# A change to a kernel

A Trainium2 kernel in raw Bass. Each change is traced through the code before it is run; then its result is given, and at the end why.

## The inputs

From the reference program:

~~~python
D_MODEL = 1024
BATCH = 1
SEQ = 256
DEPTH = 2
GRID_W = 64
CTX_LEN = 256
EPS = 1e-6
ROPE_THETA = 10000.0
NEG = -1e30
HEAD_DIM = 64
BLOCK = 128
WINDOW = 128
FOURIER_DIM = D_MODEL // 2
FOURIER_GROUPS = 4
FOURIER_GROUP_DIM = FOURIER_DIM // FOURIER_GROUPS
WIN_HEADS = (D_MODEL // 2) // HEAD_DIM
WIN_KV_HEADS = WIN_HEADS // 4
MIX_IN_DIM = FOURIER_DIM + (WIN_HEADS + 2 * WIN_KV_HEADS) * HEAD_DIM
DIFF_HEADS = D_MODEL // (2 * HEAD_DIM)
FFN_DIM = 2816
N_EXPERTS = 8
TOP_K = 2
EXPERT_DIM = 7 * D_MODEL // 2
kernel_name = "hybrid_fourier_window_diffattn_moe_dit"
_drawn_inputs = setup_inputs
def setup_inputs(seed: int = 0) -> dict:
    key = jax.random.key(seed)
    ks = jax.random.split(key, 20)
    n_even = (DEPTH + 1) // 2
    n_odd = DEPTH // 2
    f32 = jnp.float32
    def w(k, shape, fan_in, gain=1.0):
        return jax.random.normal(k, shape, f32) * (gain * fan_in ** -0.5)
    return {
        "x": jax.random.normal(ks[0], (BATCH, SEQ, D_MODEL), f32),
        "c": jax.random.normal(ks[1], (BATCH, D_MODEL), f32),
        "ctx": jax.random.normal(ks[2], (BATCH, CTX_LEN, D_MODEL), f32),
        "c_ctx": jax.random.normal(ks[3], (D_MODEL,), f32),
        "ada_w": w(ks[4], (DEPTH, D_MODEL, 6 * D_MODEL), D_MODEL, 0.5),
        "ada_b": 0.01 * jax.random.normal(ks[5], (DEPTH, 6 * D_MODEL), f32),
        "norm_g": 1.0 + 0.01 * jax.random.normal(ks[6], (DEPTH, 4, D_MODEL), f32),
        "mix_in_w": w(ks[7], (n_even, D_MODEL, MIX_IN_DIM), D_MODEL),
        "mix_out_w": w(ks[8], (n_even, D_MODEL, D_MODEL), D_MODEL),
        "win_sink": 0.5 * jax.random.normal(ks[9], (n_even, WIN_HEADS), f32),
        "diff_qkv_w": w(ks[10], (n_odd, D_MODEL, 3 * D_MODEL), D_MODEL),
        "diff_out_w": w(ks[11], (n_odd, D_MODEL, D_MODEL), D_MODEL),
        "diff_lambda": 0.1 * jax.random.normal(ks[12], (n_odd, 4, HEAD_DIM), f32),
        "diff_subln_g": 1.0 + 0.01 * jax.random.normal(ks[13], (n_odd, 2 * HEAD_DIM), f32),
        "ffn_in_w": w(ks[14], (n_even, D_MODEL, 2 * FFN_DIM), D_MODEL),
        "ffn_out_w": w(ks[15], (n_even, FFN_DIM, D_MODEL), FFN_DIM),
        "router_w": w(ks[16], (n_odd, D_MODEL, N_EXPERTS), D_MODEL),
        "expert_in_w": w(ks[17], (n_odd, N_EXPERTS, D_MODEL, 2 * EXPERT_DIM), D_MODEL),
        "expert_out_w": w(ks[18], (n_odd, N_EXPERTS, EXPERT_DIM, D_MODEL), EXPERT_DIM),
    }
def setup_inputs(seed=0):
    import zlib
    import numpy as np
    out = dict(_drawn_inputs(seed))
    spreads = {}
    factors = {'norm_g': 3.357, 'win_sink': 64.0, 'diff_subln_g': 26.904}
    for name, (base, spread) in spreads.items():
        noise = np.random.default_rng([zlib.crc32(name.encode()), seed]).standard_normal(out[name].shape)
        drawn = base * np.exp(spread * noise) if base else spread * noise
        out[name] = __import__('jax').numpy.asarray(drawn.astype(out[name].dtype))
    for name, factor in factors.items():
        out[name] = (out[name] * factor).astype(out[name].dtype)
    return out
~~~

## The kernel

This version passes the check below. Parts that the changes do not touch are left out, as marked.

~~~python
from contextlib import ExitStack
import math
import numpy as np
import concourse.bass as bass
from concourse import mybir
F32 = mybir.dt.float32
F32R = mybir.dt.float32r
I32 = mybir.dt.int32
ACT = mybir.ActivationFunctionType
ALU = mybir.AluOpType
AX_X = mybir.AxisListType.X
P = 128
D = 1024
DK = D // P
SEQ = 256
TILES = 4
XT = 2
# ... lines 18 to 26 left out
SMALL = 64
N_SMALL = 2
STEPS = 4
# ... lines 30 to 34 left out
RAW = 6
SPL = 3
BLK = 2048
# ... lines 38 to 47 left out
def step_blocks(kind, s_, ahead=0):
    return [(kind, s_, b, ahead) for b in range(WIDTH[s_] // (128 if kind == "in" else 256))]
HEAD = step_blocks("in", 0)
LAST = []
# ... lines 52 to 54 left out
LAST = LAST + step_blocks("out", STEPS - 1)
EB = len(CYCLE)
ROUND = HEAD + CYCLE * (NE - 1) + LAST
# ... lines 58 to 69 left out
T_ID, T_TRI, T_ROPE, T_DFT = 0, 128, 384, 576
T_MOE = T_DFT + 1280
T_ALL = T_MOE + 128 * 3 + 16
def constant_tables():
# ... lines 74 to 79 left out
    for tile in range(XT):
        tok = tile * P + r
        for axis, pos in enumerate((tok // 64, tok % 64)):
            ang = (pos[:, None].astype(np.float32) * inv[None, :]).astype(np.float64)
            at = T_ROPE + tile * 32 + axis * 16
# ... lines 85 to 101 left out
def backbone(nc, x, c, ctx_in, c_ctx, ada_w, ada_b, norm_g, mix_in_w, mix_out_w, win_sink, diff_qkv_w,
# ... lines 103 to 107 left out
    RES = sb("residual", [P, TILES, D])
    WRAW = sb("w_raw", [P, RAW, BLK])
# ... lines 110 to 119 left out
    RSTD = sb("rstd", [P, 16])
# ... lines 121 to 135 left out
    LG = sb("logits", [P, 10, XT, NE])
    G9 = sb("gates", [P, XT, NE + 1])
    GCUR = sb("cur_gate", [P, XT, 1])
    PA = sb("pos_assign", [P, NE + 1, 2, XT])
    CUR = sb("cur_pa", [P, 2, XT])
# ... lines 141 to 144 left out
    WHI, WLO, HT, WORK, MODB, T2 = area(("w_hi", [P, SPL, BLK], F32R), ("w_lo", [P, SPL, BLK], F32R),
# ... lines 146 to 150 left out
    _, POST2 = area(("pad_p", [P, W0 - 4096], F32), ("post2", [P, 4, D], F32))
    (WMOE, HTE, YS, PTR, YACC, ONEHOT, SIL) = area(
        ("w_moe", [P, 2 * SPL, BLK], F32), ("h_te", [P, DK, CAP], F32), ("y_split", [P, 2, D], F32R),
        ("onehot_t", [P, 2 * P], F32R), ("y_acc", [P, XT, D], F32), ("onehot", [P, XT, CAP], F32),
        ("silu_g", [P, 768], F32))
    _, HN = area(("pad_b", [P, W0 + 12288], F32), ("h_nat", [P, XT, D], F32))
    _, HTF = area(("pad_c", [P, W0 + 4096], F32), ("h_tf", [P, DK, 256], F32))
    TM = RES[:, 2, 0:400]
    ACTN = RES[:, 3, 0:768]
    def act_split(part, k):
        return ASP[:, part, k, :] if k < 2 else HT[:, part, (k - 2) % 8, :]
# ... lines 162 to 169 left out
    F_N = work(0, TILES, 512)
    V0 = work(2048, TILES, P)
# ... lines 172 to 177 left out
    K_N = work(6144, TILES, P)
    ROT0 = work(6656, 512)
    QROT = work(10496, 512)
    Q_N = work(7168, TILES, 512)
    ACTF = work(0, FFN // P, 512)
    SILF = work(11264, 2, 512)
    V1 = work(0, TILES, D)
    QT1 = work(4096, DK, 256)
    KT1 = work(6144, DK, 512)
    NAT = work(10240, TILES, 512)
    OA = work(10240, XT, D)
    ROT1 = MODB[:, 0:512]
    XN = {0: work(5120, TILES, D), 1: work(0, TILES, D), 2: work(4096, TILES, D)}
    TF = {0: work(0, 2, 512), 1: work(4096, 2, 512), 2: work(8192, 2, 512)}
    JUNK0 = work(1024, D)
    POST = {0: (work(5120, 2, D), work(7168, D), work(8192, D), work(9216, D)),
            1: (work(0, 2, D), work(2048, D), work(11264, D), work(3072, D)),
            2: (POST2[:, 0:1, :], POST2[:, 1, :], POST2[:, 2, :], POST2[:, 3, :]),
            3: (work(0, 1, D), work(1024, D), work(2048, D), work(3072, D))}
    SCB, SHB, NGB = work(0, D), work(1024, D), work(2048, D)
# ... lines 198 to 205 left out
    mod = nc.dram_tensor("mod_scratch", [2, 2, 6 * D], F32, kind="Internal").ap()
    ps = stack.enter_context(nc.psum_tensor("ps", [P, 8, 512], F32))
    def sem(name):
        return stack.enter_context(nc.semaphore(name))
    rows_in = [sem(f"rows_in{i}") for i in range(3)]
    mod_stored = [sem(f"mod_stored{i}") for i in range(GROUPS)]
    bias_in = [sem(f"bias_in{i}") for i in range(2)]
    landed = [sem(f"landed{i}") for i in range(RAW)]
    w_landed = [sem(f"w_landed{i}") for i in range(RING)]
# ... lines 215 to 220 stand in the diff
    rope_in = sem("rope_in")
    crow_in = sem("crow_in")
    small_in = sem("small_in")
    gate_in = sem("gate_in")
# ... lines 225 to 240 left out
    rstd_ready = sem("rstd_ready")
    xn_ready = sem("xn_ready")
    norm_tr = sem("norm_tr")
    tf_ready = sem("tf_ready")
# ... lines 245 to 312 left out
    def rows256(w, k0):
        return [(w[k0 * P:(k0 + 2) * P, 0:D].rearrange("(k p) n -> p k n", p=P), (2, D), 0, P)]
# ... lines 315 to 334 left out
    for n in range(2):
        blocks += [cols512(diff_out_w[0], 4 * h, 512 * n) for h in range(2)]
    assert len(blocks) == B_MOE
    def slot_view(slot, dims, p0, pn):
        v = WRAW[p0:p0 + pn, slot, :]
# ... lines 340 to 347 stand in the diff
    raw_order += [("ada", a) for a in range(44, 48)] + [("w", B_DOUT + 2), ("w", B_DOUT + 3)]
    assert len(raw_order) == N_RAW
    slot_w, land_w, slot_a, land_a, total = {}, {}, {}, {}, [0] * RAW
    for n, (kind, i) in enumerate(raw_order):
        s = n % RAW
        total[s] += 16 * (len(blocks[i]) if kind == "w" else 1)
        if kind == "w":
            slot_w[i], land_w[i] = s, total[s]
# ... lines 356 to 359 left out
    def ring(n):
# ... lines 361 to 363 left out
        if r < 2 + RAW:
            return WRAW[:, (N_RAW + r - 2) % RAW, :]
# ... lines 366 to 383 left out
    def _(sp):
# ... lines 385 to 387 left out
        for t in range(XT):
            sp.dma_start(RES[:, t, :], x[0, t * P:(t + 1) * P, :]).then_inc(x_in, 16)
        for n, (kind, i) in enumerate(raw_order):
            if n >= RAW:
                was, j = raw_order[n - RAW]
                if was == "w":
                    sp.wait_ge(lo_done, j + 1)
                else:
                    sp.wait_ge(ada_used, j + 1)
            slot = n % RAW
            if kind == "ada":
                sp.dma_start(WRAW[:, slot, :], ada_block(i)).then_inc(landed[slot], 16)
# ... lines 400 to 406 stand in the diff
                sp.dma_start(T2[:, 0:448], tables[:, T_TRI:T_TRI + 448]).then_inc(tab_in, 16)
                sp.dma_start(DFT, tables[:, T_DFT:T_DFT + 1280]).then_inc(tab_in, 16)
                sp.dma_start(SINK[:], win_sink.broadcast_to([P, 8])).then_inc(tab_in, 16)
                sp.dma_start(GSUB[:, 0:1], diff_subln_g.rearrange("a p -> p a")).then_inc(small_in, 16)
                sp.dma_start(RW[:], router_w[0].rearrange("(k p) e -> p k e", p=P)).then_inc(small_in, 16)
        def fetch(e, n, order=None):
            kind, s_, b, ahead = ROUND[n]
            w, done = moe_view(n), w_landed[n % RING]
            e = e + ahead if ahead else e
# ... lines 416 to 419 left out
            elif kind == "out":
                rows = expert_out_w[0, e, 1024 * s_ + 256 * b:1024 * s_ + 256 * b + 256, :]
                sp.dma_start(w, rows.rearrange("(j p) n -> p j n", p=P)).then_inc(done, 16)
            elif s_ < STEPS - 1:
# ... lines 424 to 432 left out
        def experts(rnd):
            if rnd == 0:
                sp.wait_ge(scores, U0 + U1)
                for n in range(RING):
                    if 2 <= n < 2 + RAW:
                        was, j = raw_order[N_RAW - RAW + n - 2]
                        if was == "w":
                            sp.wait_ge(lo_done, j + 1)
                        else:
                            sp.wait_ge(ada_used, j + 1)
                    elif n == 2 + RAW:
# ... lines 444 to 471 left out
        for t in range(XT):
            sp.wait_ge(fin_rdy, t + 1)
            sp.dma_start(out[0, t * P:(t + 1) * P, :], RES[:, t, :]).then_inc(out_done, 16)
        sp.wait_ge(out_done, 16 * XT)
    @block.gpsimd
    def _(pool):
        def bias(g):
            for c_ in range(4):
                at = 2048 * (g % 3) + 512 * c_
                src = ada_b[g // 3:g // 3 + 1, at:at + 512].broadcast_to([2, 512])
                pool.dma_start(MT[32 * c_:32 * c_ + 2, g % 2, :], src).then_inc(bias_in[g % 2], 16)
        def store(g):
            pool.wait_ge(ada_out, g + 1)
            for c_ in range(4):
                at = 2048 * (g % 3) + 512 * c_
                pool.dma_start(mod[g // 3, :, at:at + 512],
                               MT[32 * c_:32 * c_ + 2, g % 2, :]).then_inc(mod_stored[g], 16)
        def mod_rows(s):
# ... lines 490 to 496 left out
            for st in range(2):
                src = mod[layer, st, piece * D:(piece + 2) * D].rearrange("(k p) -> k p", p=P)
                pool.dma_start(MROW[16 * st:16 * st + 16, s % 2, :], src).then_inc(rows_in[s], 16)
        def gate_rows(p):
            layer, piece, gi = [(0, 2, 1), (0, 5, 3), (1, 2, 1), (1, 5, 3)][p]
            gb, ngb = POST[p][0], POST[p][1]
            for st in range(gb.shape[1]):
                src = mod[layer, st:st + 1, piece * D:(piece + 1) * D]
                pool.dma_start(gb[:, st, :], src.broadcast_to([P, D])).then_inc(gate_in, 16)
            pool.dma_start(ngb, norm_g[layer, gi:gi + 1, :].broadcast_to([P, D])).then_inc(gate_in, 16)
# ... lines 507 to 536 left out
        pool.dma_start(SCB, mod[1, 0:1, 4 * D:5 * D].broadcast_to([P, D])).then_inc(moe_in, 16)
        pool.dma_start(SHB, mod[1, 0:1, 3 * D:4 * D].broadcast_to([P, D])).then_inc(moe_in, 16)
        pool.dma_start(NGB, norm_g[1, 2:3, :].broadcast_to([P, D])).then_inc(moe_in, 16)
# ... lines 540 to 543 left out
    def _(act):
        at = [0]
        def hi_upto(n):
            for b in range(at[0], min(n, B_MOE)):
                act.wait_ge(landed[slot_w[b]], land_w[b])
                if b >= SPL:
                    act.wait_ge(used, b - SPL + 1)
                act.activation(WHI[:, b % SPL, :], WRAW[:, slot_w[b], :], ACT.Copy).then_inc(hi_done, 1)
            at[0] = max(at[0], n)
        event, squared = [0], [0]
        def sqrt(c0, n):
            event[0] += 1
            act.wait_ge(ms_ready, event[0])
            act.activation(STD[:, c0:c0 + n], MS[:, c0:c0 + n], ACT.Sqrt).then_inc(std_ready, 1)
        def square(src, junk, col):
            if squared[0]:
# ... lines 560 to 569 stand in the diff
                               TF[s][:, n % 2, :].rearrange("p (k t) -> p k t", k=2), ACT.Copy).then_inc(ht_hi, 1)
        def square_products(p, tiles):
            for t in tiles:
                square(ps[:, 2 * t:2 * t + 2, :], POST[p][3].rearrange("p (a b) -> p a b", a=2), t)
        def xn(s, event_n, tiles):
            act.wait_ge(rstd_ready, event_n)
            for t in tiles:
                act.activation(XN[s][:, t, :], RES[:, t, :], ACT.Copy, scale=RSTD[:, 4 + t:5 + t]).then_inc(xn_ready, 1)
        def boundary(p, first):
            s = p + 1
            for st in range(2):
                tiles = (2 * st, 2 * st + 1)
                if st == 0:
                    hi_upto(first + 1)
                act.wait_ge(prod_done, p + 1) if st == 0 else act.wait_ge(used, first)
                square_products(p, tiles)
                if st == 1:
                    norm_hi(s, 0)
                    hi_upto(first + SPL)
                sqrt(2 * st, 2)
                if st == 0:
                    hi_upto(first + 2)
                for t in tiles:
                    act.wait_ge(post_done, 4 * p + t + 1)
                    square(RES[:, t, :], POST[p][3], 4 + t)
                sqrt(4 + 2 * st, 2)
                xn(s, 2 * p + st + 3, tiles[:1])
            norm_hi(s, 1)
        def act_hi_part(k):
# ... lines 599 to 601 left out
            elif k >= 2:
                act.wait_ge(used, B_FFNOUT)
            act.activation(act_split(0, k), ACTF[:, k, :], ACT.Copy).then_inc(hidden_hi, 1)
# ... lines 605 to 608 left out
        act.activation(CST[:, :, 0:2], ps[:, 7, 0:16].rearrange("p (s k) -> p k s", s=2),
                       ACT.Copy).then_inc(cond_rdy, 1)
        act.wait_ge(x_in, 32)
        for t in range(XT):
# ... lines 613 to 627 stand in the diff
        act.wait_ge(used, B_MIXIN + 4)
        for t in range(2, 4):
            ins = act.activation(Q_N[:, t, :].rearrange("p (j g d) -> p g j d", g=2, j=4),
                                 ps[:, 4 + t, :].rearrange("p (g j d) -> p g j d", g=2, j=4), ACT.Copy)
        ins.then_inc(q_ctx, 1)
        act.wait_ge(used, B_MIXIN + 5)
        act.activation(K_N[:, 2:4, :], ps[:, 2:4, 0:P], ACT.Copy)
        act.activation(V0[:, 2:4, :], ps[:, 2:4, P:2 * P], ACT.Copy).then_inc(kv_ctx, 1)
        for n in range(9):
            if n < 8:
# ... lines 638 to 640 left out
                act.activation(AT0[:, n % 2, :], ps[:, 4 + n % 2, :], ACT.Copy).then_inc(at_ready, 1)
            if n >= 1:
                u = n - 1
                act.wait_ge(dft2, u + 1)
                act.activation(HT[:, 0, u % 4, 256 * (u // 4):256 * (u // 4) + 256], ps[:, Z_BANK[u % 2], 0:256],
                               ACT.Copy).then_inc(z_hi, 1)
        act.wait_ge(qk_tr, 1)
        act.activation(KT0, ps[:, 0, :], ACT.Copy).then_inc(qk_evac, 1)
        for j in range(4):
            act.wait_ge(qk_tr, j + 2)
            act.activation(QT0[:, j, :], ps[:, (j + 1) % 4, :], ACT.Copy).then_inc(qk_evac, 1)
# ... lines 652 to 660 left out
        def output0(u):
            t, j = u // 4, u % 4
            act.wait_ge(pv_done, u + 1)
            act.activation(HT[:, 0, 4 + j, t * P:t * P + P], ps[:, 6, 0:P], ACT.Copy).then_inc(z_hi, 1)
        exps0(0)
        exps0(1)
        for u in range(U0):
            nc_ = 4 if u < 8 else 2
            for kv in range(2):
# ... lines 670 to 672 left out
                act.activation(PTU[:, u % 2, kv, 0:nc_, :],
                               ps[:, 4 + kv, 0:nc_ * P].rearrange("p (c q) -> p c q", c=nc_),
                               ACT.Copy).then_inc(pt_even if kv == 0 else pt_odd, 1)
# ... lines 676 to 679 left out
            if u in (13, 15):
                hi_upto(B_MIXOUT + (u - 11) // 2)
        output0(U0 - 1)
        hi_upto(B_MIXOUT + 2 + SPL)
        boundary(0, B_FFNIN)
        for i in range(FG):
# ... lines 686 to 689 left out
            hi_upto(B_FFNIN + 2 * i + 1 + SPL)
            if i < FG - 1:
                hi_upto(B_FFNIN + 2 * i + 2 + SPL)
# ... lines 693 to 697 left out
        for m in range(-SPLIT_AHEAD, FG - 2 + 1):
            hi_upto(B_FFNOUT + m + SPL)
# ... lines 700 to 703 left out
        def nat_evac_q(n):
            act.wait_ge(nat_tr, n + 1)
            b0 = 4 * (n % 2)
            if n < 2:
                act.activation(QT1[:, 4 * n:4 * n + 4, :],
                               ps[:, b0 + 2:b0 + 4, :].rearrange("p b (j t) -> p (b j) t", j=2),
                               ACT.Copy).then_inc(nat_evac, 1)
            else:
                act.activation(KT1[:, 4 * (n - 2):4 * (n - 2) + 4, :], ps[:, b0:b0 + 4, :],
                               ACT.Copy).then_inc(nat_evac, 1)
        for n in range(6):
            b0 = 4 * (n % 2)
            hi_upto(min(B_QKV + 2 * n + 1 + SPL, B_DOUT))
            if 1 <= n <= 4:
                nat_evac_q(n - 1)
            hi_upto(min(B_QKV + 2 * n + 2 + SPL, B_DOUT))
            act.wait_ge(used, B_QKV + 2 * n + 2)
            if n in (2, 3):
                act.wait_ge(nat_tr, n)
                act.activation(NAT[:, 2:4, :], ps[:, b0 + 2:b0 + 4, :], ACT.Copy).then_inc(nat_ctx, 1)
            if n >= 4:
                act.activation(V1[:, 0:2, 512 * (n - 4):512 * (n - 4) + 512], ps[:, b0:b0 + 2, :],
                               ACT.Copy).then_inc(v_even, 1)
# ... lines 727 to 737 left out
        def output1(u):
            t, h, r = u // 8, u % 8, 2 * (u % 4)
            act.wait_ge(pv_done, U0 + u + 1)
            act.activation(OA[:, t, P * h:P * h + P], ps[:, 6, 0:P], ACT.Copy, scale=RL[:, r:r + 1])
# ... lines 742 to 747 left out
        for u in range(U1):
# ... lines 749 to 752 left out
            act.activation(PT2[:, p, :, :], ps[:, 4 + p, :].rearrange("p (c q) -> p c q", c=4),
                           ACT.Copy).then_inc(pt_even if p == 0 else pt_odd, 1)
# ... lines 755 to 778 left out
        for b in range(4):
            act.wait_ge(h_tr, b + 1)
            act.activation(HTF[:, 4 * (b % 2):4 * (b % 2) + 4, P * (b // 2):P * (b // 2) + P],
                           ps[:, b, :].rearrange("p (k t) -> p k t", k=4), ACT.Copy).then_inc(h_evac, 1)
        act.wait_ge(d_ready, 1)
        act.activation(LG[:, 9, :, 0:1], LG[:, 9, :, 1:2], ACT.Exp).then_inc(e_ready, 1)
        def experts(rnd):
            base = moe_base(rnd)
            def hte(n, cap):
                act.wait_ge(gather_rdy, n)
                if cap == SMALL:
                    act.activation(HTE[:, :, 0:SMALL], ps[:, 5, :].rearrange("p (k s) -> p k s", k=DK),
                                   ACT.Copy).then_inc(hte_ready, 1)
                    return
                act.activation(HTE[:, 0:5, :], ps[:, 5, 0:5 * CAP].rearrange("p (k s) -> p k s", k=5), ACT.Copy)
                act.activation(HTE[:, 5:8, :], ps[:, 6, 0:3 * CAP].rearrange("p (k s) -> p k s", k=3),
                               ACT.Copy).then_inc(hte_ready, 1)
            def step_end(s_):
                return 8 + max(n for n, x in enumerate(LAST) if x[:2] == ("in", s_)) + 1
            def silu(e, s_, ahead=0):
# ... lines 799 to 802 left out
                else:
                    act.wait_ge(used, base + e * EB + 8 - ahead)
# ... lines 805 to 810 left out
            def transposed(e, s_):
                J = STEPS * NE * rnd + e * STEPS
                act.wait_ge(tr_ready, J + (s_ + 1))
                if capacity(rnd, e) == SMALL:
                    n = 4 * P if s_ < STEPS - 1 else 2 * P
                    act.activation(ACTT[:, s_ % 2, 0:n], ps[:, 5, 0:n], ACT.Copy).then_inc(actt_ready, 1)
                elif s_ == STEPS - 1:
                    act.activation(ACTT[:, s_ % 2, 0:384], ps[:, 5, 0:384], ACT.Copy).then_inc(actt_ready, 1)
                else:
                    act.activation(ACTT[:, s_ % 2, 0:512], ps[:, 5, :], ACT.Copy)
                    act.activation(ACTT[:, s_ % 2, 512:768], ps[:, 6, 0:256], ACT.Copy).then_inc(actt_ready, 1)
            def yhi(e, last):
                act.wait_ge(used, base + e * EB + 8 + len(LAST if last else CYCLE))
                for p0, np_, bank, c0, nc_, q0, d0 in PIECES[capacity(rnd, e)]:
                    ins = act.activation(YS[q0:q0 + np_, 0, d0:d0 + nc_], ps[p0:p0 + np_, bank, c0:c0 + nc_], ACT.Copy)
                ins.then_inc(y_hi, 1)
            def cycle(e, last=False):
# ... lines 828 to 832 left out
                act.activation(PTR[0:cap, :], ps[0:cap, 7, 0:2 * P], ACT.Copy).then_inc(pt_done, 1)
# ... lines 834 to 858 left out
        sqrt(4, 2)
    @block.tensor
    def _(pe):
# ... lines 862 to 870 left out
        def ada(a):
# ... lines 872 to 874 left out
            pe.wait_ge(landed[slot_a[a]], land_a[a])
            for c_ in range(4):
                ins = mm(ps[32 * c_:32 * c_ + 32, 7, :], CST[:, k, :],
                         WRAW[:, slot_a[a], 512 * c_:512 * c_ + 512], k == 0, k == DK - 1)
            ins.then_inc(ada_used, 1)
        def norm_tr_stage(s, st):
            pe.wait_ge(xn_ready, 4 * s + 2 * st + 2)
# ... lines 882 to 884 left out
            elif s == 0 and st:
                pe.wait_ge(cols_read, 1)
            for u in range(4):
# ... lines 888 to 890 left out
                for k in range(2):
                    for t in range(2):
                        ins = pe.transpose(ps[:, bank, 256 * k + P * t:256 * k + P * t + P],
                                           XN[s][:, 2 * st + t, (2 * u + k) * P:(2 * u + k + 1) * P], ID[:])
                ins.then_inc(norm_tr, 1)
        def linear(b, src, streams, banks, before=None, done=None, between=None,
# ... lines 897 to 912 stand in the diff
                    if i == len(streams) - 1:
                        ins.then_inc(used, 1)
                    elif h == 1 and done:
                        ins.then_inc(prod_done, 1)
# ... lines 917 to 919 left out
        for a in range(5):
            ada(a)
        norm_tr_stage(0, 0)
        for a in range(5, DK):
            ada(a)
        pe.wait_ge(rows_in[0], 16)
        pe.transpose(ps[:, 5, 0:8], MROW[32:40, 0, :], ID[32:40, 32:40]).then_inc(cols_tr, 1)
        pe.wait_ge(ada_out, 1)
        for j in range(4):
            ins = pe.transpose(ps[:, 6, j * P:(j + 1) * P], MT[:, 0, j * P:(j + 1) * P], ID[:])
        ins.then_inc(row_tr, 1)
# ... lines 931 to 937 stand in the diff
        pe.wait_ge(lo_done, b + 1)
        wh = WHI[:, b % SPL, :].rearrange("p (k n) -> p k n", k=8)
        wl = WLO[:, b % SPL, :].rearrange("p (k n) -> p k n", k=8)
        for t in range(TILES):
# ... lines 942 to 948 left out
        for n in range(9):
            if n < 8:
# ... lines 951 to 957 left out
                ada(DK + n)
# ... lines 959 to 970 left out
        for t in range(TILES):
            ins = pe.transpose(ps[:, 0, t * P:(t + 1) * P], K_N[:, t, :], ID[:])
        ins.then_inc(qk_tr, 1)
        for j in range(4):
# ... lines 975 to 978 left out
            for t in range(TILES):
                ins = pe.transpose(ps[:, (j + 1) % 4, t * P:(t + 1) * P], Q_N[:, t, j * P:(j + 1) * P], ID[:])
            ins.then_inc(qk_tr, 1)
        def scores0(u):
# ... lines 983 to 987 left out
            for kv in range(2):
                q_ = QT0[HD * kv:HD * kv + HD, j, t * P:(t + 1) * P]
                if t < XT:
# ... lines 991 to 993 left out
            if t < XT:
# ... lines 995 to 998 left out
        def values0(u):
# ... lines 1000 to 1003 left out
            for c_ in range(nc_):
                tk = c_ if t < XT else c_ + 2
# ... lines 1006 to 1012 left out
        for u in range(U0):
# ... lines 1014 to 1027 left out
            ada(2 * DK + u)
# ... lines 1029 to 1033 left out
        for i in range(FG):
# ... lines 1035 to 1038 left out
            for part, (t0, t1) in enumerate(parts):
                if part == 1:
                    norm_tr_stage(1, 1)
                for h in range(2):
                    b = B_FFNIN + 2 * i + h
                    pe.wait_ge(lo_done, b + 1)
                    wh = WHI[:, b % SPL, :].rearrange("p (k u n) -> p k u n", k=4, u=2)
                    wl = WLO[:, b % SPL, :].rearrange("p (k u n) -> p k u n", k=4, u=2)
                    for k in range(4):
                        kk = 4 * h + k
                        if i == 0:
                            wait_ht(1)(part, max(kk, 4) if part == 0 else kk)
                        for u in range(2):
                            for f in range(2):
                                o = ps[:, b0 + 2 * u + f, t0:t1]
                                mm(o, wh[:, k, u, f * P:(f + 1) * P], HT[:, 0, kk, t0:t1], kk == 0, False)
# ... lines 1055 to 1058 left out
        def second_product(m, tiles):
            b = B_FFNOUT + m
            pe.wait_ge(lo_done, b + 1)
            wh = WHI[:, b % SPL, :].rearrange("p (k n) -> p k n", k=4)
            wl = WLO[:, b % SPL, :].rearrange("p (k n) -> p k n", k=4)
            for k in range(2):
                kk = 2 * m + k
                pe.wait_ge(hidden_lo, kk + 1)
# ... lines 1067 to 1075 left out
        for st in range(2):
# ... lines 1077 to 1099 left out
        for n in range(6):
            if n >= 2:
                pe.wait_ge(nat_evac, n - 1)
            if n == 1:
                pe.wait_ge(post_done, 2 * TILES)
            between = {1: lambda: norm_tr_stage(2, 1), 2: lambda: nat_transposes(1), 3: lambda: nat_transposes(2),
                       4: lambda: nat_transposes(3)}.get(n)
            linear(B_QKV + 2 * n, HT, [range(2) if n < 2 else range(4)], 4 * (n % 2), between=between,
                   at=2 if n == 1 else 5, before=wait_ht(2) if n == 0 else None)
# ... lines 1109 to 1194 left out
        def hidden(s_, m, j, tg):
            if s_ < STEPS - 1:
                x = 2 * m + j
                at = 128 * x + 32 * tg if m < 2 else 128 * (x - 4) + 96 if tg == 0 else \
                    128 * (4 + j) + 64 * (tg - 1) + 32 * (m - 2)
            else:
                x = 2 * m + j
                at = 128 * x + 32 * tg if m < 1 else 128 * (x - 2) + 96 if tg == 0 else \
# ... lines 1203 to 1223 left out
        def small_out_block(s_, m, w):
            for j in range(2):
                first = s_ == 0 and m == 0 and j == 0
                last = s_ == STEPS - 1 and m == 1 and j == 1
                for n in range(4):
                    c_, tg = n // 2, n % 2
                    at = 128 * (2 * (m % 2) + j) + 32 * (2 * (m // 2) + tg) if s_ < STEPS - 1 else \
# ... lines 1231 to 1234 left out
        def experts(rnd):
            def gather(n, cap):
                pe.wait_ge(onehot_rdy, n)
                for k in range(DK):
                    bank, at = (5, k) if k < 5 or cap == SMALL else (6, k - 5)
# ... lines 1240 to 1272 left out
            def product(e, n, J, cap):
                kind, s_, b, ahead = ROUND[n]
                in_, out_ = (in_block, out_block) if cap == CAP else (small_in_block, small_out_block)
                if kind == "in":
                    if b == 0:
                        pe.wait_ge(act_done, FG + J + STEPS * ahead + s_)
# ... lines 1279 to 1289 left out
            def cycle(e, last=False):
                J = STEPS * NE * rnd + e * STEPS
                N = 9 * rnd + e
                at = len(ROUND) - len(LAST) if last else 8
                for n in range(at, len(ROUND) if last else 8 + EB):
                    kind, s_, b, ahead = ROUND[n]
# ... lines 1296 to 1299 left out
                    product(0 if last else e, n, J, capacity(rnd, 0 if rnd else e + ahead))
# ... lines 1301 to 1318 left out
                    if (kind, s_, b) == ("out", 0, 3):
                        pe.wait_ge(acc_done, N * 4 + 5)
                        for t in range(XT):
# ... lines 1322 to 1351 left out
    def _(dve):
        at = [0]
# ... lines 1354 to 1358 left out
        def lo_upto(n):
            for b in range(at[0], min(n, B_MOE)):
                dve.wait_ge(hi_done, b + 1)
                dve.tensor_tensor(WLO[:, b % SPL, :], WRAW[:, slot_w[b], :], WHI[:, b % SPL, :].bitcast(F32),
                                  ALU.subtract).then_inc(lo_done, 1)
            at[0] = max(at[0], n)
        event, squared, rstds = [0], [0], [0]
        def rstd(c0, n, count, lk=link):
            ms, std, y0, y1 = (v[:, c0:c0 + n] for v in (MS, STD, Y0, Y1))
            lk(dve.tensor_scalar(ms, SS[:, c0:c0 + n], 1.0 / count, EPS, ALU.mult, ALU.add))
            dve.sem_inc(ms_ready, 1)
            event[0] += 1
            dve.wait_ge(std_ready, event[0])
            lk(dve.reciprocal(y0, std))
            lk(dve.tensor_tensor(y1, y0, y0, ALU.mult))
            lk(dve.tensor_tensor(y1, y1, ms, ALU.mult))
            lk(dve.tensor_scalar(y1, y1, -0.5, 1.5, ALU.mult, ALU.add))
            lk(dve.tensor_tensor(RSTD[:, c0:c0 + n], y0, y1, ALU.mult))
        def wait_squares(n):
            squared[0] += n
            dve.wait_ge(sq_done, squared[0])
        def ada_rows(g):
# ... lines 1381 to 1387 stand in the diff
                    for i in range(2):
                        link(dve.tensor_copy(COL[:, 16 * i:16 * i + 16].rearrange("p (c j) -> p c j", c=4),
                                             ps[:, 6, :].rearrange("p (j c r) -> p c j r", j=4, c=4)[:, :, :, i]))
                    dve.wait_ge(cols_tr, 1)
                    link(dve.tensor_copy(COL[:, 32:40], ps[:, 5, 0:8]))
                else:
                    dve.wait_ge(cols_tr, s + 1)
                    link(dve.tensor_copy(COL[:], ps[:, 3, 0:40]))
                dve.sem_inc(cols_read, 1)
                for i in range(2):
                    ins = dve.scalar_tensor_tensor(out=ACOL[:, i, :], in0=COL[:, 16 * i + 8:16 * i + 16], scalar=1.0,
                                                   in1=COL[:, 32:40], op0=ALU.add, op1=ALU.mult)
                link(ins)
            def low(u):
                n = 8 * s + 4 * st + u
                dve.wait_ge(ht_hi, n + 1)
                cols = slice(256 * st, 256 * st + 256)
# ... lines 1405 to 1412 stand in the diff
                    dve.wait_ge(ht_lo, n - 1)
                for k in range(2):
                    ins = dve.tensor_scalar(TF[s][:, n % 2, 256 * k:256 * k + 256],
                                            ps[:, UNIT_BANK[s][st][u], 256 * k:256 * k + 256],
# ... lines 1417 to 1425 stand in the diff
            for st in range(gb.shape[1]):
                link(dve.tensor_tensor(gb[:, st, :], gb[:, st, :], ngb, ALU.mult))
        def update(p, t):
            gb, _, tmp, _ = POST[p]
            link(dve.scalar_tensor_tensor(out=tmp.rearrange("p (a b) -> p a b", a=2), in0=ps[:, 2 * t:2 * t + 2, :],
                                          scalar=RSTD[:, t:t + 1],
                                          in1=gb[:, t // 2, :].rearrange("p (a b) -> p a b", a=2),
                                          op0=ALU.mult, op1=ALU.mult))
            link(dve.tensor_tensor(RES[:, t, :], RES[:, t, :], tmp, ALU.add))
            dve.sem_inc(post_done, 1)
        def boundary(p, first, count):
            s = p + 1
            lo_upto(first + 1)
            gates(p, count)
            for st in range(2):
                wait_squares(2)
                rstd(2 * st, 2, D)
                for t in (2 * st, 2 * st + 1):
                    update(p, t)
                if st == 0:
                    lo_upto(first + 2)
                wait_squares(2)
                rstd(4 + 2 * st, 2, D)
                dve.sem_inc(rstd_ready, 1)
                t = 2 * st + 1
                dve.tensor_scalar(XN[s][:, t, :], RES[:, t, :], RSTD[:, 4 + t:5 + t], None,
                                  ALU.mult).then_inc(xn_ready, 1)
                modulate(s, st)
                if st == 0:
                    lo_upto(first + SPL)
        def act_lo_part(k):
            dve.wait_ge(hidden_hi, k + 1)
            dve.wait_ge(act_done, k // 2 + 1)
            dve.tensor_tensor(act_split(1, k), ACTF[:, k, :], act_split(0, k).bitcast(F32),
                              ALU.subtract).then_inc(hidden_lo, 1)
# ... lines 1461 to 1475 left out
                link(dve.tensor_tensor(end.rearrange("p (j g d) -> p g j d", g=2, j=4), dst.rearrange(gjd, g=2, j=4),
                                       rot.rearrange(gjd, g=2, j=4), ALU.add))
        link(dve.memset(CST[:], 0.0))
        dve.memset(MT, 0.0).then_inc(mt_zero, 1)
# ... lines 1480 to 1493 stand in the diff
        for t in range(XT):
            rotate(QROT, ps[:, 4 + t, :], t, 8, ROT0, Q_N[:, t, :])
        dve.sem_inc(q_x, 1)
        dve.wait_ge(used, B_MIXIN + 5)
        for t in range(XT):
            rotate(K_N[:, t, :], ps[:, t, 0:P], t, 2, ROT0[:, 0:P])
        dve.tensor_copy(V0[:, 0:2, :], ps[:, 0:2, P:2 * P]).then_inc(kv_x, 1)
        for u in range(8):
            dve.wait_ge(z_hi, u + 1)
            o = HT[:, 0, u % 4, 256 * (u // 4):256 * (u // 4) + 256]
            dve.tensor_tensor(HT[:, 1, u % 4, 256 * (u // 4):256 * (u // 4) + 256],
                              ps[:, Z_BANK[u % 2], 0:256], o.bitcast(F32), ALU.subtract).then_inc(z_lo, 1)
        ada_rows(1)
        link(dve.tensor_scalar(SINK[:], SINK[:], -1.0, None, ALU.mult))
        def maxima0(u):
# ... lines 1509 to 1513 left out
            dve.tensor_tensor(TS[:, p:p + 2], NEGM[:, p:p + 2], SINKU[:, j, :], ALU.subtract).then_inc(negmax, 1)
# ... lines 1515 to 1523 left out
        def output0(u):
            t, j = u // 4, u % 4
            dve.wait_ge(z_hi, 8 + u + 1)
            dve.tensor_tensor(HT[:, 1, 4 + j, t * P:t * P + P], ps[:, 6, 0:P],
                              HT[:, 0, 4 + j, t * P:t * P + P].bitcast(F32), ALU.subtract).then_inc(z_lo, 1)
# ... lines 1529 to 1531 left out
        for u in range(U0):
# ... lines 1533 to 1540 left out
            if u in (13, 15):
                lo_upto(B_MIXOUT + (u - 11) // 2)
        ada_rows(3)
        output0(U0 - 1)
        lo_upto(B_MIXOUT + 2 + SPL)
        boundary(0, B_FFNIN, 48)
        for i in range(FG):
# ... lines 1548 to 1550 left out
            lo_upto(B_FFNIN + 2 * i + 1 + SPL)
            if i < FG - 1:
                lo_upto(B_FFNIN + 2 * i + 2 + SPL)
# ... lines 1554 to 1557 left out
        for m in range(-SPLIT_AHEAD, FG - 2 + 1):
            lo_upto(B_FFNOUT + m + SPL)
# ... lines 1560 to 1564 left out
        for n in range(6):
            b0 = 4 * (n % 2)
            lo_upto(min(B_QKV + 2 * n + 1 + SPL, B_DOUT))
            lo_upto(min(B_QKV + 2 * n + 2 + SPL, B_DOUT))
            dve.wait_ge(used, B_QKV + 2 * n + 2)
            if n < 4:
                if n:
                    dve.wait_ge(nat_tr, n)
                for t in range(XT):
                    rotate(NAT[:, t, :], ps[:, b0 + t, :], t, 8, ROT1)
                dve.sem_inc(nat_x, 1)
# ... lines 1576 to 1586 left out
        dve.sem_inc(lam_dve, 1)
        dve.wait_ge(lam_exp, 1)
        link(dve.tensor_tensor(LAM[:, 1:2], LAM[:, 3:4], LAM[:, 2:3], ALU.subtract))
# ... lines 1590 to 1592 left out
        dve.sem_inc(lam_dve, 1)
# ... lines 1594 to 1598 left out
        def sub_norm(t):
            rstd(8 * t, 8, 2 * HD)
            o = OA[:, t, :].rearrange("p (h d) -> p h d", h=8)
            r = RSTD[:, 8 * t:8 * t + 8].unsqueeze(2).broadcast_to([P, 8, P])
# ... lines 1603 to 1630 left out
        for b in range(4):
            dve.wait_ge(z_hi, 8 + U0 + b + 1)
            dve.scalar_tensor_tensor(out=ZT[:, 1, 2 * b:2 * b + 2, :],
                                     in0=ps[:, b, :].rearrange("p (h t) -> p h t", h=2), scalar=GSUB[:, 1:2],
                                     in1=ZT[:, 0, 2 * b:2 * b + 2, :].bitcast(F32), op0=ALU.mult,
                                     op1=ALU.subtract).then_inc(z_lo, 1)
# ... lines 1637 to 1669 left out
        dve.sem_inc(assign_rdy, 1)
        link(dve.tensor_tensor(DF, M2, M1, ALU.subtract))
        dve.sem_inc(d_ready, 1)
# ... lines 1673 to 1684 left out
        def expert_order():
# ... lines 1686 to 1699 left out
            dve.sem_inc(order_rdy, 1)
        def overflow_flag():
# ... lines 1702 to 1705 left out
            dve.sem_inc(flag_rdy, 1)
        def experts(rnd):
# ... lines 1708 to 1743 left out
            if rnd:
                dve.wait_ge(gather_rdy, NE * rnd)
                if rnd == 1:
                    less = RANK[:, 2, :].unsqueeze(2).broadcast_to([P, NE, XT])
                    dve.tensor_tensor(PA[:, 0:NE, 0, :], PA[:, 0:NE, 0, :], less, ALU.subtract).then_inc(caps_taken, 1)
# ... lines 1749 to 1761 left out
            def cycle(e, last=False):
# ... lines 1763 to 1767 left out
                if not last:
                    at = order[e + 1] if rnd == 0 else e + 1
# ... lines 1770 to 1806 left out
        for t in range(XT):
# ... lines 1808 to 1810 left out
            dve.sem_inc(fin_rdy, 1)
# ... lines 1812 to 1834 left out
~~~

## The check

Each version is built for the chip and then run in the instruction-level simulator with its race detector on. The run must end, and the outputs must be finite and agree with the reference within bounds. A version can fail by a data race, a semaphore race, a deadlock, NaN or inf, wrong values, a read of memory that it has not written, or a refusal by the build. The simulator fills memory that was never written with NaN and refuses most reads of bytes that still belong to an earlier tile. The race detector takes semaphore waits and drains, with what follows from them, as order. Queue order serves between TensorE's matmuls and transposes, except in the row-tile case below; on another engine it does not order a compute instruction's write after an earlier compute instruction's read, whatever the distance. It also counts as data races, when nothing orders them, two engines on one PSUM bank and 32-partition quadrant, reads included; two matmuls from different row tiles of one tiling mode into one bank and quadrant; and two Pool instructions in which different Q7 cores both read or both write the same 16 partitions, the cores being counted from each operand's start partition. A wait on an engine's compute instruction covers its earlier compute instructions. Most reads of SBUF or PSUM bytes last written under another tensor's name are refused, padding included.

## Change 1, to the kernel above

~~~diff
--- before.py
+++ after.py
@@ -215,6 +215,8 @@
     hi_done = sem("hi_done")
     lo_done = sem("lo_done")
     used = sem("used")
+    hi_half = sem("hi_half")
+    lo_half = sem("lo_half")
     x_in = sem("x_in")
     ctx_in_sem = sem("ctx_in_sem")
     tab_in = sem("tab_in")
@@ -340,8 +342,7 @@
         if len(dims) == 4:
             return v.rearrange("p (k u n) -> p k u n", k=dims[0], u=2)[:, :, dims[3], :]
         return v.rearrange("p (k n) -> p k n", k=dims[0])
-    raw_order = [("ada", a) for a in range(5)] + [("w", 0)] + [("ada", a) for a in range(5, 8)]
-    raw_order += [("w", r) for r in range(1, 5)]
+    raw_order = [("ada", a) for a in range(8)] + [("w", r) for r in range(5)]
     raw_order += [("ada", a) for a in range(8, 28)] + [("w", 5), ("w", 6)]
     raw_order += [("ada", a) for a in range(28, 32)] + [("w", r) for r in range(7, B_DOUT)]
     raw_order += [("ada", a) for a in range(32, 44)] + [("w", B_DOUT), ("w", B_DOUT + 1)]
@@ -400,7 +401,7 @@
                 continue
             for src, dims, p0, pn in blocks[i]:
                 sp.dma_start(slot_view(slot, dims, p0, pn), src).then_inc(landed[slot], 16)
-            if i == 1:
+            if i == 0:
                 for t in range(XT):
                     sp.dma_start(RES[:, XT + t, :], ctx_in[0, t * P:(t + 1) * P, :]).then_inc(ctx_in_sem, 16)
             if i == 2:
@@ -560,10 +561,10 @@
                 act.wait_ge(sq_done, squared[0])
             squared[0] += 1
             act.activation(junk, src, ACT.Square, accum_out=SS[:, col:col + 1]).then_inc(sq_done, 1)
-        def norm_hi(s, st, mid=None):
+        def norm_hi(s, st, ahead=None):
             for u in range(4):
-                if u == 2 and mid:
-                    mid()
+                if ahead:
+                    ahead(u)
                 n = 8 * s + 4 * st + u
                 act.wait_ge(tf_ready, n + 1)
                 act.activation(HT[:, 0, 2 * u:2 * u + 2, 256 * st:256 * st + 256],
@@ -613,15 +614,24 @@
             square(RES[:, t, :], JUNK0, 4 + t)
         sqrt(4, 2)
         xn(0, 1, range(XT))
-        hi_upto(1)
-        norm_hi(0, 0, lambda: hi_upto(2))
-        act.wait_ge(ctx_in_sem, 32)
-        for t in range(XT, TILES):
-            square(RES[:, t, :], JUNK0, 4 + t)
-        sqrt(6, 2)
-        xn(0, 2, range(XT, TILES))
+        act.wait_ge(landed[slot_w[0]], land_w[0])
+        for h in range(2):
+            act.activation(WHI[:, 0, 1024 * h:1024 * h + 1024], WRAW[:, slot_w[0], 1024 * h:1024 * h + 1024],
+                           ACT.Copy).then_inc(hi_half if h == 0 else hi_done, 1)
+        at[0] = 1
+        def ctx_norm(u):
+            if u == 1:
+                act.wait_ge(ctx_in_sem, 32)
+                square(RES[:, 2, :], JUNK0, 6)
+            elif u == 2:
+                hi_upto(2)
+                square(RES[:, 3, :], JUNK0, 7)
+            elif u == 3:
+                sqrt(6, 2)
+                xn(0, 2, (2,))
+        norm_hi(0, 0, ctx_norm)
+        norm_hi(0, 1)
         hi_upto(SPL)
-        norm_hi(0, 1)
         hi_upto(B_MIXIN + 2 + SPL)
         act.wait_ge(used, B_MIXIN + 2)
         act.activation(F_N, ps[:, 0:4, :], ACT.Copy).then_inc(f_copied, 1)
@@ -897,16 +907,20 @@
                    at=5, step=1):
             for i, tiles in enumerate(streams):
                 for h in range(2):
-                    pe.wait_ge(lo_done, b + h + 1)
+                    pe.wait_ge(lo_half, 1) if b + h == 0 else pe.wait_ge(lo_done, b + h + 1)
                     wh = WHI[:, (b + h) % SPL, :].rearrange("p (k n) -> p k n", k=4)
                     wl = WLO[:, (b + h) % SPL, :].rearrange("p (k n) -> p k n", k=4)
                     for k in range(4):
                         kk = 4 * h + k
+                        if b + kk == 2:
+                            pe.wait_ge(lo_done, 1)
                         if between and i == 0 and kk == at:
                             between()
                         if before:
                             before(i, kk)
                         for t in tiles:
+                            if b + kk == 0 and t == 1:
+                                pe.wait_ge(tf_ready, 2)
                             ins = split3([ps[:, banks + step * t, :]], src[:, 0, kk, t * P:(t + 1) * P],
                                          src[:, 1, kk, t * P:(t + 1) * P], [wh[:, k, :]], [wl[:, k, :]],
                                          kk == 0, kk == 7)
@@ -931,7 +945,7 @@
         def wait_ht(s):
             return lambda st, kk: pe.wait_ge(ht_lo, 8 * s + 4 * st + kk // 2 + 1)
         linear(B_MIXIN, HT, [(0, 1), (2, 3)], 0, before=wait_ht(0), between=lambda: norm_tr_stage(0, 1),
-               at=7)
+               at=6)
         linear(B_MIXIN + 2, HT, [range(4)], 4)
         pe.wait_ge(f_copied, 1)
         b = B_MIXIN + 4
@@ -1381,7 +1395,7 @@
             dve.wait_ge(ada_used, DK * (g + 1))
             dve.wait_ge(bias_in[g % 2], 64 * (g // 2 + 1))
             dve.tensor_tensor(MT[:, g % 2, :], ps[:, 7, :], MT[:, g % 2, :], ALU.add).then_inc(ada_out, 1)
-        def modulate(s, st, mid=None):
+        def modulate(s, st, mid=None, ahead=None):
             if st == 0:
                 if s == 0:
                     dve.wait_ge(row_tr, 1)
@@ -1405,8 +1419,8 @@
                 dve.tensor_tensor(HT[:, 1, 2 * u:2 * u + 2, cols], TF[s][:, n % 2, :].rearrange("p (k t) -> p k t", k=2),
                                   HT[:, 0, 2 * u:2 * u + 2, cols].bitcast(F32), ALU.subtract).then_inc(ht_lo, 1)
             for u in range(4):
-                if u == 2 and mid:
-                    mid()
+                if ahead:
+                    ahead(u)
                 n = 8 * s + 4 * st + u
                 dve.wait_ge(norm_tr, n + 1)
                 if n % 8 >= 2:
@@ -1417,9 +1431,13 @@
                                             ACOL[:, st, 2 * u + k:2 * u + k + 1],
                                             COL[:, 16 * st + 2 * u + k:16 * st + 2 * u + k + 1], ALU.mult, ALU.add)
                 ins.then_inc(tf_ready, 1)
-                if u:
+                if mid:
+                    mid(u)
+                    low(u)
+                elif u:
                     low(u - 1)
-            low(3)
+            if not mid:
+                low(3)
         def gates(p, count):
             gb, ngb = POST[p][0], POST[p][1]
             dve.wait_ge(gate_in, count)
@@ -1480,14 +1498,25 @@
         wait_squares(2)
         rstd(4, 2, D)
         dve.sem_inc(rstd_ready, 1)
-        lo_upto(1)
         ada_rows(0)
-        modulate(0, 0, lambda: lo_upto(2))
-        wait_squares(2)
-        rstd(6, 2, D)
-        dve.sem_inc(rstd_ready, 1)
+        def first_blocks(u):
+            if u < 2:
+                dve.wait_ge(hi_half if u == 0 else hi_done, 1)
+                part = slice(1024 * u, 1024 * u + 1024)
+                dve.tensor_tensor(WLO[:, 0, part], WRAW[:, slot_w[0], part], WHI[:, 0, part].bitcast(F32),
+                                  ALU.subtract).then_inc(lo_half if u == 0 else lo_done, 1)
+                at[0] = u
+            elif u == 2:
+                lo_upto(2)
+        def ctx_norm(u):
+            if u == 3:
+                wait_squares(2)
+                rstd(6, 2, D)
+                dve.sem_inc(rstd_ready, 1)
+                dve.tensor_scalar(XN[0][:, 3, :], RES[:, 3, :], RSTD[:, 7:8], None, ALU.mult).then_inc(xn_ready, 1)
+        modulate(0, 0, first_blocks, ctx_norm)
+        modulate(0, 1)
         lo_upto(SPL)
-        modulate(0, 1)
         dve.wait_ge(tab_in, 48)
         lo_upto(B_MIXIN + 2 + SPL)
         dve.wait_ge(used, B_MIXIN + 4)
~~~

### Trace

1. Hunks in order.
   - Semaphores `hi_half` and `lo_half` are added.
   - `raw_order` puts ada 0..7 first, then w0..w4.
   - The context load moves from block 1 to block 0.
   - `norm_hi` calls `ahead(u)` on every unit.
   - ACT splits block 0's `WHI` into halves and runs the context norm inside stage 0.
   - `linear` waits on `lo_half`, then `lo_done` at `b + kk == 2`, and on `tf_ready` 2 before t == 1.
   - The stage 1 transposes move from kk 7 to kk 6.
   - `modulate` gains per-unit `mid` and `ahead`, with `low(u)` in line when `mid` is set.
   - DVE splits `WLO` block 0 and writes `XN[0]` tile 3 itself.

2. Load ring, RAW = 6. New positions: ada0..5 in slots 0..5, ada6 slot 0, ada7 slot 1, w0 slot 2 (n=8), w1 slot 3, w2 slot 4, w3 slot 5, w4 slot 0 (n=12).
   - w0 waits `ada_used` 3, w1 waits 4, w2 waits 5, w3 waits 6, w4 waits 7. Those are the old occupants.
   - n=13 (ada8, slot 1) waits `ada_used` 8. n=14 (ada9, slot 2) waits `lo_done` 1, which is now the second half of block 0, so both halves have been read.
   - The list still has 13 entries before ada8, so `N_RAW` and the expert ring positions keep their values. `slot_w` and `land_w` are computed from the list.
   - Each `landed` semaphore gets its next block's DMAs only after the previous user has consumed the last block. No two fills of one slot are in flight.

3. Does moving the context load expose a buffer? The context load goes to `RES[:, 2..3]`, first read after `ctx_in_sem` 32. The i == 2 load stays at n=10, behind `ada_used` 5 as before.

4. ACT order: squares 1 and 2, sqrt, xn of tiles 0 and 1, `landed` for w0, two `WHI` halves (`hi_half` 1, `hi_done` 1), then stage 0.
   - u=0: `tf_ready` 1, `ht_hi` 1.
   - u=1: context wait, square of tile 2 (`sq_done` 3), `tf_ready` 2, `ht_hi` 2.
   - u=2: block 1 (`hi_done` 2), square of tile 3 (`sq_done` 4), `tf_ready` 3, `ht_hi` 3.
   - u=3: `ms_ready` 2, `rstd_ready` 2, xn of tile 2, `tf_ready` 4, `ht_hi` 4.

5. DVE order: `ada_rows(0)`, column work, then the units.
   - u=0: `norm_tr` 1, `tf_ready` 1, `hi_half` 1, `lo_half` 1, `ht_hi` 1, `ht_lo` 1.
   - u=1: `tf_ready` 2, `hi_done` 1, `lo_done` 1, `ht_hi` 2, `ht_lo` 2.
   - u=2: `ht_lo` 1 already met, `tf_ready` 3, `hi_done` 2, `lo_done` 2, `ht_hi` 3, `ht_lo` 3.
   - u=3: waits `sq_done` 4, raises `ms_ready` 2, waits `std_ready` 2, raises `rstd_ready`, writes XN tile 3, then `tf_ready` 4.

6. Is there a cycle between ACT and DVE? ACT's `ht_hi` 3 needs `tf_ready` 3, which needs only `ht_lo` 1. DVE's `sq_done` 4 is given by ACT before it waits for `tf_ready` 3. DVE's `std_ready` 2 is given by ACT at u=3 before it waits for `tf_ready` 4. The chain always advances.

7. PE in the cycle? Stage 0 transposes (`norm_tr` 1..4) are all issued before `cols_tr`, `row_tr` and `linear`. PE's `ada_out` 1 comes from `ada_rows(0)`, no longer preceded by a weight wait. At kk=6, `xn_ready` 4 depends on ACT and DVE u=3, and neither needs PE beyond `norm_tr` 4. `norm_tr` 5..8 follow, feeding `modulate(0, 1)`, and stream 1 waits `ht_lo` 5..8. No deadlock.

8. Host-side counters. ACT sets `at[0] = 1` before `hi_upto(2)`. DVE ends `first_blocks(1)` with `at[0] = 1`, so `lo_upto(2)` takes block 1 only, and `lo_upto(SPL)` block 2. `hi_done` and `lo_done` each count one per block.

9. Halves against the product. `wh` is viewed as 4 k of 512, so the first 1024 columns are k 0 and 1. kk 0 and 1 need `lo_half`; kk 2 meets `if b + kk == 2: pe.wait_ge(lo_done, 1)`. `B_MIXIN` is set in a left-out line; blocks 0 onward belong to the first product by the raw order, so it reads as 0. In the product at base 2 that wait repeats harmlessly. kk 4 waits `lo_done` 2.

10. `xn_ready` now has two incrementing engines here too. Stage 0's wait for 2 could be met by something else? DVE's increment follows `sq_done` 4, issued by ACT after both early xn copies, and also `norm_tr` 3, which PE raises after its wait. Stage 1 waits 4, the total. The count is unambiguous.

11. `XN[0][:, 3, :]` written by DVE: `RES` tile 3 is ordered through ACT's `ctx_in_sem` wait and `sq_done` 4; `RSTD[:, 7:8]` was written under `link`, the same form `boundary` uses. fp32 SBUF operands, legal. `JUNK0` covers work 1024..2047, `TF[0]` 0..1023 and `XN[0]` 5120..9215: disjoint, so squaring amid the units is safe.

12. `TF` double buffer. Unit n=2 rewrites buffer 0 after `ht_lo` 1, covering DVE's read and, through `ht_hi` 1, ACT's. n=4 waits `ht_lo` 3, the last reader of buffer 0. `low(u)` right after its own `tensor_scalar` reads `TF` through `ht_hi`, which ACT raised after `tf_ready`. Ordered.

13. PSUM banks 0 and 1 for tiles 0 and 1. Formerly `ht_lo` 1 followed the DVE read of unit 1; now `low(0)` precedes it. The product into bank 1 would meet that read, but `if b + kk == 0 and t == 1: pe.wait_ge(tf_ready, 2)` closes it if unit 1 sits in bank 1. Bank 0 is covered by `ht_lo` 1 if unit 0 sits there. `UNIT_BANK` is left out. Units 2 and 3 were unread at kk=0 in the passing version too, so they are outside banks 0 and 1.

14. The transposes at kk=6 come before `before(0, 6)`, so PE has only `ht_lo` 3. DVE may still be reading stage 0's unit 3, since the xn increment precedes that read. Does stage 1 reuse unit 3's bank? Stage 1 must avoid banks 0 and 1, which are accumulating, and its `cols_read` wait points to banks 5 and 6, which hold the columns. Stage 0 ran while 5, 6 and 7 were to be written, so its units lie in 0..4. The layout 0..3 then 4..7 fits every wait; the table and lines 888 to 890 are not visible. On that layout there is no overlap.

15. Stream 1 writes banks 2 and 3 after `ht_lo` 5, later than all stage 0 reads. `linear(B_MIXIN + 2)` into banks 4..7 follows `ht_lo` 8. `boundary` calls `modulate` without `mid`, leaving its order unchanged.

16. Forecast: a pass. The riskiest access is the stage 1 transpose group issued with unit 3 still unread, resting on disjoint banks; next is bank 1, closed by `pe.wait_ge(tf_ready, 2)`. If something fails, it would be a PSUM conflict from step 14.

Verdict before the run: it passes the check (chance of passing: 81 in 100).

### Result

The version passed the check. It also gave the right result on a Trainium2 chip.

## Why change 1 passed

A near version failed with a data race:

~~~text
PsumBankConflict: PSUM bank conflict (core 0): PE WRITE(ps) and the earlier DVE READ(ps) both use PSUM bank 1, partitions 0-31, and nothing orders them: the earlier instruction is DVE instruction #20 and engine PE is only synchronized with DVE instructions through #18.
[cut]
~~~

From that version to this one:

~~~diff
--- before.py
+++ after.py
@@ -920,4 +920,6 @@
                             before(i, kk)
                         for t in tiles:
+                            if b + kk == 0 and t == 1:
+                                pe.wait_ge(tf_ready, 2)
                             ins = split3([ps[:, banks + step * t, :]], src[:, 0, kk, t * P:(t + 1) * P],
                                          src[:, 1, kk, t * P:(t + 1) * P], [wh[:, k, :]], [wl[:, k, :]],
~~~

The weakest place is PSUM bank 1 at the first product. The old `modulate` called `low(u - 1)`, so `ht_lo` 1 came after DVE had read unit 1's bank. With `mid` set, `low(u)` runs at once: `ht_lo` 1 now comes before unit 1's `tensor_scalar` pair. PE's wait through `before` at kk 0 therefore no longer covers that read, and tile 1 writes `ps[:, banks + step * t, :]`, bank 1.

`if b + kk == 0 and t == 1:` with `pe.wait_ge(tf_ready, 2)` restores the order. `tf_ready` 2 sits on the last read of unit 1, and a wait on a compute instruction covers the engine's earlier compute instructions.

The near version lacks exactly those two lines. Its message names a PE write and DVE read #20 in bank 1, with PE ordered only through #18. #18 is likely `low(0)`, and #20 likely one of unit 1's reads; the message gives no source line. The rule is the check's: two engines on one bank and quadrant need an order. The Trainium skill's PSUM page agrees, reporting `PSUM_COLLISION` when such accesses meet in time. Whether the near version collides on a chip is not run.

The trace in hindsight. The forecast was right. Step 13 decided it: it found that `low(0)` now precedes unit 1's read and named the closing wait. The near version's message confirms a DVE read in bank 1, which step 13 held only as "if unit 1 sits in bank 1".

Step 6 is false in "which needs only `ht_lo` 1": `tf_ready` 3 also needs `norm_tr` 3, and on DVE's queue it follows `low(1)`, hence `ht_hi` 2 and `hi_done` 1. ACT raises both before waiting for `tf_ready` 3, so the absence of a cycle stands.

Step 7 is false in "neither needs PE beyond `norm_tr` 4": before its units, DVE also waits for `ada_used` 8, `row_tr` 1 and `cols_tr` 1, which PE raises after `norm_tr` 4. PE issues all of them before `linear`, so there is still no deadlock.

Step 14 guessed the layout "0..3 then 4..7" from left-out lines, and step 9 took `B_MIXIN` as 0. The pass settles the step 14 doubt for the checker, without proving that layout.

To carry over. When a change moves a signalling instruction ahead of another PSUM read on the same engine, recheck each consumer that used its count as cover for that read, bank by bank.
